# A change to a kernel

A Trainium2 kernel in raw Bass. Each change is traced through the code before it is run; then its result is given, and at the end why.

## The inputs

From the reference program:

~~~python
D_MODEL = 1024
BATCH = 1
SEQ = 512
DEPTH = 1
GRID_W = 64
N_HEADS = 8
HEAD_DIM = 64
ATTN_WIDTH = N_HEADS * HEAD_DIM
CONV_WIDTH = D_MODEL // 2
CONV_K = 3
WIN_ROWS_MAX = 8
WIN_COLS = 16
Q_COL_BLOCK = 16
KEY_COL_SPAN = 32
D_FF = 4 * D_MODEL
EPS = 1e-6
NEG_INF = -1e30
PROJ_SPLITS = [ATTN_WIDTH, ATTN_WIDTH, ATTN_WIDTH, CONV_WIDTH, CONV_WIDTH, CONV_WIDTH, D_MODEL]
PROJ_WIDTH = 3 * ATTN_WIDTH + 3 * CONV_WIDTH + 2 * D_MODEL
DEPTH_2 = 2
N_A_LAYERS = DEPTH_2 // 2
N_B_LAYERS = DEPTH_2 - N_A_LAYERS
D_FF_2 = 2816
RMS_EPS = 1e-6
RWKV_HEAD = 64
RWKV_HEADS = D_MODEL // RWKV_HEAD
DECAY_LORA = 64
AAA_LORA = 64
GATE_LORA = 128
GN_EPS = 64e-5
ATT_HEAD = 64
Q_HEADS = D_MODEL // ATT_HEAD
KV_HEADS = 4
GROUP = Q_HEADS // KV_HEADS
WINDOW = 128
BLOCK = 128
KV_WIDTH = KV_HEADS * ATT_HEAD
MASK_VALUE = -1e30
_drawn_inputs = setup_inputs
def setup_inputs(seed=0):
    out = dict(first_inputs(seed))
    for name, value in second_inputs(seed + 1).items():
        if name != "x":
            out[name + "_2"] = value
    return out
def setup_inputs(seed=0):
    import zlib
    import numpy as np
    out = dict(_drawn_inputs(seed))
    spreads = {}
    factors = {'q_norm_g': 8.0,
     'k_norm_g': 8.0,
     'rwkv_w1_2': 8.0,
     'rwkv_w2_2': 8.0,
     'rwkv_gn_b_2': 3.492,
     'attn_b_q_2': 8.0}
    for name, (base, spread) in spreads.items():
        noise = np.random.default_rng([zlib.crc32(name.encode()), seed]).standard_normal(out[name].shape)
        drawn = base * np.exp(spread * noise) if base else spread * noise
        out[name] = __import__('jax').numpy.asarray(drawn.astype(out[name].dtype))
    for name, factor in factors.items():
        out[name] = (out[name] * factor).astype(out[name].dtype)
    return out
~~~

## The kernel

This version passes the check below. Parts that the changes do not touch are left out, as marked.

~~~python
from contextlib import ExitStack
import numpy as np
from concourse import mybir
from concourse.alu_op_type import AluOpType as ALU
F32 = mybir.dt.float32
F32R = mybir.dt.float32r
ACT = mybir.ActivationFunctionType
AX_X = mybir.AxisListType.X
P = 128
T = 512
D = 1024
NT = D // P
# ... lines 13 to 48 left out
for _name, _k in [("ident", 128), ("ones", 128), ("blk64", 128), ("blk1", 128), ("sel", 128), ("mean", 1),
                  ("strict", 64), ("incl", 64), ("eye", 64), ("cen", 64), ("firstT", 64), ("first", 64),
                  ("lev0", 64), ("lev1", 64), ("lev2", 64), ("lev3", 64), ("lev4", 64), ("sinks", 16)]:
    CST[_name] = _c0
    _c0 += _k
NCST = _c0
def constants():
    c = np.zeros((P, NCST), np.float32)
    i = np.arange(P)
    c[:, CST["ident"]:CST["ident"] + 128] = np.eye(P)
# ... lines 59 to 71 left out
    c[:, CST["first"]:CST["first"] + 64] = -((r % 2 == 1) & (k == r - 1)).astype(np.float32)
    for n, s in enumerate((2, 4, 8, 16, 32)):
        c[:, CST[f"lev{n}"]:CST[f"lev{n}"] + 64] = -(((r // s) % 2 == 1) & (k // s == r // s - 1)).astype(np.float32)
    return c
def spread_rows():
    return (np.arange(16)[:, None] == np.arange(1024)[None, :] // 64).astype(np.float32)
def scan_restart():
    return np.broadcast_to((np.arange(T) % CH != 0).astype(np.float32), (P, T)).copy()
NA_CLASS = (0, 1, 1, 2)
NA_KEY0 = (0, 8, 24, 32)
def na_tables():
    r, cc = np.divmod(np.arange(P), 16)
    kr, kc = np.divmod(np.arange(256), 32)
    mask = np.zeros((P, 3, 256), np.float32)
    rel_r = kr[None, :] - r[:, None] + 7
    rel_c = np.zeros((P, 3, 256), np.int64)
    for n, j in enumerate((0, 1, 3)):
        q = 16 * j + cc
        key = NA_KEY0[j] + kc
        start = np.clip(q - 8, 0, 48)
        ok = (key[None, :] >= start[:, None]) & (key[None, :] < start[:, None] + 16)
        mask[:, n, :] = np.where(ok, 0, MASKED)
        rel_c[:, n, :] = np.clip(key[None, :] - q[:, None] + 15, 0, 30)
    return mask, rel_r, rel_c
def swa_masks():
    q, s = np.arange(P)[:, None], np.arange(256)[None, :]
    ok = (s - 128 <= q) & (s > q)
    table = np.zeros((P, 2, 257), np.float32)
    table[:, :, 0:256] = np.stack([np.where(ok & (s >= 128), 0, MASKED), np.where(ok, 0, MASKED)], 1)
    return table
def build(nc, x_in, stream, vec_in, cst_in, spread_in, restart_in, bias_in, mask_in, swa_in,
          x_out):
    ctx = ExitStack()
    with ctx:
        def sb(name, shape, dt=F32):
            return ctx.enter_context(nc.sbuf_tensor(name, shape, dt))
        def sem(name):
            return ctx.enter_context(nc.semaphore(name))
        w_raw = sb("w_raw", [P, 2, SLAB])
        w_hi = sb("w_hi", [P, 2, SLAB], F32R)
        w_lo = sb("w_lo", [P, 2, SLAB], F32R)
        x = sb("x_res", [P, NT, T])
        ybuf = sb("ybuf", [P, NT, T + 2])
        work = sb("work", [P, 24, T])
        work_r = nc.alloc_sbuf_tensor_at("work_r", [P, 24, T], F32R, offset=nc.sbuf_base - 24 * T * 4)
        scratch = sb("scratch", [P, 4, T])
        vecs = sb("vecs", [P, NVEC])
        cst = sb("cst", [P, NCST])
        gains8 = sb("gains8", [P, 1])
        b_q8 = sb("b_q8", [P, 8])
        omu = sb("omu", [P, 48])
        oma = sb("oma", [P, 8])
        small = sb("small", [P, 32])
        spare = sb("spare", [P, 2])
        area = sb("area", [P, 32, T])
        base = nc.sbuf_base - 32 * T * 4
        act_hi = nc.alloc_sbuf_tensor_at("act_hi", [P, NT, T], F32R, offset=base)
        act_lo = nc.alloc_sbuf_tensor_at("act_lo", [P, NT, T], F32R, offset=base + 8 * T * 4)
        hid_hi = nc.alloc_sbuf_tensor_at("hid_hi", [P, NT, T], F32R, offset=base + 16 * T * 4)
        hid_lo = nc.alloc_sbuf_tensor_at("hid_lo", [P, NT, T], F32R, offset=base + 24 * T * 4)
        ps = ctx.enter_context(nc.psum_tensor("ps", [P, 8, 512], F32))
        spill = nc.dram_tensor("spill", [8, P, NT, T], F32).ap()
        R_, K_, V_, LW_, A_, G_, Y_, BON_ = range(8)
        S = {n: sem(n) for n in (
            "vecs_loaded", "consts_loaded", "x_loaded", "x2_loaded", "bias_loaded", "spread_loaded", "swa_loaded", "out_stored",
            "raw0_loaded", "raw1_loaded", "hi_made", "lo_made", "slab_mm", "banks0_free", "banks1_free",
            "half_mm", "half_out", "half_sq", "hi_half", "sq_made", "sq_added", "sum_mm", "mean_made", "root_made", "diag_made", "rstd_mm", "gdiag_made", "grstd_mm",
# ... lines 139 to 145 stand in the diff
            "job_mm", "dve_jobs", "act_jobs", "pe_waited",
            "g_loaded", "g7_loaded", "gn_sq", "gn_root", "gn_affine", "gn_recip", "gn_gated", "gn_hi", "gn_lo",
        )}
        raw_loaded = (S["raw0_loaded"], S["raw1_loaded"])
        banks_free = (S["banks0_free"], S["banks1_free"])
        def c(name, a=0, n=None, p0=0, p1=P):
            n = n if n is not None else {"ident": 128, "ones": 128, "blk64": 128, "blk1": 128, "sel": 16}.get(name, 64)
            return cst[p0:p1, CST[name] + a:CST[name] + a + n]
        def vec(name, k=0):
            return vecs[:, VEC[name] + k:VEC[name] + k + 1]
        def pairs(t):
            return t[:, :, 0:T].rearrange("p (a b) t -> p a b t", b=2)
        def banks(a, n=2):
            return ps[:, a:a + n, :]
        yflat = ybuf[:].rearrange("p k t -> p (k t)")
        def qk_squares(j):
            return area[:, (16 if j < 4 else 20) + j, :]
        spread, rows16, restart = yflat[:, 0:1024], yflat[0:16, 1024:1536], yflat[:, 1536:2048]
        rows16b = scratch[0:16, 2, :]
        MIX = (1, 4, 5, 0, 2, 3)
        def u_now(k):
            return ybuf[:, k, 1:T + 1]
        sinks = cst[:, NCST - 16:NCST]
        p_buf = yflat[:, 0:2056].rearrange("p (b h k) -> p b h k", b=4, h=2)
        pt_buf = yflat[:, 2056:3080].rearrange("p (b h a k) -> p b h a k", b=2, h=2, a=2)
        swa_mask = work[:, 18:20, :].rearrange("p k t -> p (k t)")[:, 0:514].rearrange("p (b k) -> p b k", b=2)
        NEG_MAX, SUM, MAX, RECIP = 12, 16, 20, 24
        KEYS = (256, 257)
        def tiny(at, t, count=2):
            return small[:, at + 2 * (t % count):at + 2 * (t % count) + 2]
        vb_buf = scratch[:, 2, :].rearrange("p (b k) -> p b k", b=2)
        vt_buf = scratch[:, 3, :].rearrange("p (b a k) -> p b a k", b=2, a=2)
        NORMS = ["first", "mlp"]
        for f in range(4):
            NORMS += [f"ffn{f}_post"] if f == 2 else [f"ffn{f}_pre", f"ffn{f}_post"]
            if f == 0:
                NORMS += ["mixer0_pre", "mixer0_post"]
            if f == 1:
                NORMS += ["kv"]
            if f == 2:
                NORMS += ["mixer1_pre", "mixer1_post"]
        NORM = {n: i for i, n in enumerate(NORMS)}
        PRE = [n for n in NORMS if not n.endswith("post")]
        SPLIT_NO = {n: i for i, n in enumerate(n for n in PRE if n != "mixer0_pre")}
        POST_NO = {n: i for i, n in enumerate([n for n in NORMS if n.endswith("post")])}
        PRE_AFTER = {"mixer0_post": "ffn1_pre", "ffn1_post": "kv", "ffn2_post": "mixer1_pre", "mixer1_post": "ffn3_pre"}
        SPLIT_BY_POST = set(PRE_AFTER.values())
        def squares(name):
            return work[:, 0:8, :] if name == "first" else work[:, 12:20, :]
        WEIGHTS_EARLY = {n: i for i, n in enumerate(PRE_AFTER)}
        T_BEFORE = {}
        made = 0
        for n in POST_NO:
            T_BEFORE[n] = made
            made += NT // 2 if n in PRE_AFTER else NT
        AFTER_POST = {"ffn0_post": "lora", "mixer0_post": "ffn1_in0", "ffn1_post": "kv", "ffn2_post": "q2",
                      "mixer1_post": "ffn3_in0"}
        GAIN = {"first": "norm1_g", "mlp": "norm2_g", "kv": "kv_norm_g",
                "ffn0_pre": "norm_g0", "ffn0_post": "norm_g1", "mixer0_pre": "norm_g2", "mixer0_post": "norm_g3",
                "ffn1_pre": "norm_g4", "ffn1_post": "norm_g5", "ffn2_pre": "norm_g6", "ffn2_post": "norm_g7",
                "mixer1_pre": "norm_g8", "mixer1_post": "norm_g9", "ffn3_pre": "norm_g10", "ffn3_post": "norm_g11"}
        PAIR_STEPS = {}
        made = 0
        for cn in range(4):
            PAIR_STEPS[f"mlp{cn}"] = made
            made += 4
        for f in range(4):
# ... lines 213 to 216 left out
        SCORE_BANKS = (6, 0)
        TURN_BANKS = (4, 2)
        STEPS = (16, 32)
# ... lines 220 to 361 left out
        def _(pool):
# ... lines 363 to 373 left out
            def lo_by_halves(n, count):
# ... lines 375 to 378 left out
                pool.drain()
                pool.sem_inc(S["lo_made"], 1)
            def rwkv_pool():
                pool.wait_ge(S["v_spilled"], 64)
                for m in range(1, NT):
# ... lines 384 to 387 left out
                    pool.drain()
# ... lines 389 to 396 left out
                    tt(rw("dg", m).rearrange("p (n t) -> p n t", t=CH), c("eye").unsqueeze(1).broadcast_to([P, NCH, 64]),
# ... lines 398 to 402 left out
                    pool.drain()
# ... lines 404 to 409 left out
            def gated(m):
# ... lines 411 to 414 left out
                pool.drain()
                tt(work[:, m, :], work[:, m, :], gate(m), ALU.mult).then_inc(S["gn_gated"], 1)
            def softmax(a):
                g0, steps = 16 * a, STEPS[a]
                for t in range(steps):
                    if a == 0:
                        tile, j = divmod(t, 4)
                        if t >= 2:
                            pool.wait_ge(S["at_vt"], t - 1)
                        v = work[:, 8 + tile, :].rearrange("p (r c) -> p r c", c=64)[:, :, NA_KEY0[j]:NA_KEY0[j] + 32]
                        nc.gpsimd.tensor_copy(vb_buf[:, t % 2, :].rearrange("p (r c) -> p r c", c=32), v).then_inc(S["at_vblk"], 1)
                    pool.wait_ge(S["at_recip"], g0 + t + 1)
# ... lines 427 to 429 left out
                    inst.then_inc(S["at_p"], 1)
# ... lines 431 to 456 left out
        def _(pe):
            mm = nc.tensor.matmul
# ... lines 459 to 474 left out
            def product(s, m, k, hi, lo, end, begin=None):
# ... lines 476 to 478 left out
                mm(out, wh, hi[:, k, :], start=(k == 0) if begin is None else begin, stop=False)
                mm(out, wh, lo[:, k, :], start=False, stop=False)
                return mm(out, wl, hi[:, k, :], start=False, stop=end)
# ... lines 482 to 496 left out
            def eager_out(key, first, kt):
                def pair_made(k):
# ... lines 499 to 501 left out
                    elif k % 2 == 0:
# ... lines 503 to 506 left out
                if name == "first":
                    pe.wait_ge(S["consts_loaded"], 16)
                slab(first, 0, 1, hi, lo, early=lambda: sums(name), middle=lambda: spread_rms(name))
                if count > 2:
                    slabs(first, count, hi, lo, begin=1)
            def post_slabs(name, first, hi, lo, kt=8, eager=None, begin=0):
                for i in range(begin, 2):
                    for s in range(2):
                        if eager is not None and i + s == 0:
                            eager()
                        else:
                            slab(first, i, s, hi, lo, kt=kt, half=S["half_mm"] if i + s == 2 else None)
                pe.wait_ge(S["sq_added"], NORM[name] + 1)
                sum_of(name, 0, True, False)
                sum_of(name, 1, False, False)
                pe.wait_ge(S["sq_made"], 4 * NORM[name] + 4)
                sum_of(name, 7, False, True).then_inc(S["sum_mm"], 1)
                stay_warm(1)
                spread_rms(name)
                stay_warm(4)
            def stay_warm(n, bank=6):
                for _ in range(n):
                    mm(ps[:, bank, :], c("ones"), cst[:, 0:512], start=True, stop=True)
            def wide_slab(first, s, hi, lo, k0):
                slab_start(first, 0, s)
                for m in range(4):
                    for k in range(4):
                        a = k * 512 + m * 128
                        wh, wl = w_hi[:, s, a:a + 128], w_lo[:, s, a:a + 128]
                        out = ps[:, 4 * s + m, :]
                        mm(out, wh, hi[:, k0 + k, :], start=(k == 0), stop=False)
                        mm(out, wh, lo[:, k0 + k, :], start=False, stop=False)
                        inst = mm(out, wl, hi[:, k0 + k, :], start=False, stop=(k == 3))
                inst.then_inc(S["slab_mm"], 1)
            def sums(name):
                pe.wait_ge(S["sq_added"], NORM[name] + 1)
                sum_of(name, 0, True, False)
                sum_of(name, 1, False, True).then_inc(S["sum_mm"], 1)
            def sum_of(name, k, start, stop):
                for t in range(4):
                    inst = mm(ps[:, 4, t:t + 1], squares(name)[:, k, 128 * t:128 * t + 128], c("mean", n=1),
                              start=(start and t == 0), stop=stop, skip_group_check=True)
                return inst
            def spread_rms(name):
                pe.wait_ge(S["diag_made"], NORM[name] + 1)
                mm(ps[:, 5, :], c("ones"), scratch[:, 2, :], start=True, stop=True).then_inc(S["rstd_mm"], 1)
            def ffn(f):
                for cn, kt in enumerate(FFN_CHUNKS):
                    key, first = f"ffn{f}_{cn}", FIRST[f"ffn{f}_in{cn}"]
                    if cn == 0 and f != 2:
                        pre_slabs(f"ffn{f}_pre", first, kt)
                    else:
                        if cn == 0:
                            eager_slab(first, act_hi, act_lo, NT, lambda k: pe.wait_ge(S["ulo2_made"], k + 1))
                            slab(first, 0, 1, act_hi, act_lo)
                        slabs(first, kt, act_hi, act_lo, begin=1 if cn == 0 else 0)
                    if cn < 2:
                        out_slabs(key, first + kt, kt)
                    else:
                        post_slabs(f"ffn{f}_post", first + kt, hid_hi, hid_lo, kt=kt,
                                   eager=lambda: eager_out(key, first + kt, kt))
            def attention(a, q_of, k_of, v_of):
                g0, steps = 16 * a, STEPS[a]
                for t in range(steps + 4):
                    if a == 1 and t == 3:
                        pe.wait_ge(banks_free[1], FIRST["o2"] // 2)
# ... lines 573 to 582 stand in the diff
                        inst.then_inc(S["at_s"], 1)
                        if t < 4:
                            stay_warm(1, bank=5 if a else 4)
                    if 3 <= t <= steps + 2:
                        u = t - 3
                        if a == 0:
                            if u:
                                pe.wait_ge(S["at_vtok"], u)
                            pe.wait_ge(S["at_vblk"], u + 1)
                            for part in range(2):
                                inst = nc.tensor.transpose(ps[:, 5, 128 * part:128 * part + 128],
                                                           vb_buf[:, u % 2, 128 * part:128 * part + 128], c("ident"))
                            inst.then_inc(S["at_vt"], 1)
                        pe.wait_ge(S["at_p"], g0 + u + 1)
                        if u >= 2:
                            pe.wait_ge(S["at_ptsb"], g0 + u - 1)
                        for h in range(2):
                            for part in range(2):
                                inst = nc.tensor.transpose(ps[:, TURN_BANKS[u % 2], 256 * h + 128 * part:256 * h + 128 * part + 128],
                                                           p_buf[:, u % 4, h, 128 * part:128 * part + 128], c("ident"))
                        inst.then_inc(S["at_pt"], 1)
                    if t >= 4:
                        u = t - 4
                        pe.wait_ge(S["at_ptsb"], g0 + u + 1)
                        if a == 0:
                            pe.wait_ge(S["at_vtok"], u + 1)
                        if u:
                            pe.wait_ge(S["at_osb"], g0 + u)
                        for h in range(2):
                            for part in range(2):
                                v = vt_buf[:, u % 2, part, 64 * h:64 * h + 64] if a == 0 else v_of(u, h, part)
                                inst = mm(ps[64 * h:64 * h + 64, 3, 0:128], v, pt_buf[:, u % 2, h, part, :],
                                          start=(part == 0), stop=(part == 1))
                        inst.then_inc(S["at_o"], 1)
            def waited():
                pe.sem_inc(S["pe_waited"], 1)
            PRODUCTS = {"kT": ("K", "dg"), "bT": ("b", "dg"), "vT": ("v", None), "KKT": ("KK", None), "KabT": ("b", "KK"), "X": ("KK", "b"),
                        "KakT": ("K", "KK"), "RkT": ("K", "R"), "RbT": ("b", "R"), "Kv": ("KakT", "vT"), "W": ("XT", "KKT"), "U": ("XT", "Kv"),
                        "M": ("W", "bT"), "Q": ("W", "RbT"), "C": ("kT", "vT", "bT", "U"), "Yo": ("vT", "RkT", "U", "RbT")}
            def by_head(out, lhs, rhs, start=True, stop=True):
                for a in (0, 64):
                    b = a + 64
                    inst = mm(out[a:b], lhs[a:b], rhs[a:b], start=start, stop=stop)
                return inst
            def rwkv_job(kind, m):
                chunk = lambda tile, n: tile[:, 64 * n:64 * n + 64]
                if kind[0] == "S":
                    n = int(kind[1])
                    return by_head(ps[:, 7, 64 * (n % 2):64 * (n % 2) + 64], chunk(rw("M", m), n), state_of(n))
                if kind == "gs":
                    heads = c("blk64").rearrange("p (h k) -> p h k", h=2)[:, :, 0]
                    for t in range(4):
                        inst = mm(ps[:, 7, 128 + 2 * t:130 + 2 * t], gn_square[:, 128 * t:128 * t + 128], heads, start=True, stop=True)
                    return inst
                out = ps[:, BANK[kind, m], :]
                if kind == "spread":
                    return mm(out, spread[0:16, 128 * m:128 * m + 128], rows16, start=True, stop=True)
                if kind == "gx":
                    for t in range(4):
                        for h in range(2):
                            inst = mm(out[64 * h:64 * h + 64, 128 * t:128 * t + 128],
                                      gn_rstd[:, 2 * t + h:2 * t + h + 1].broadcast_to([P, 64]), c("ident"), start=True, stop=True)
                    return inst
                if kind == "bonus":
                    return mm(out, rk_sums, rw("rk", m), start=True, stop=True)
                for n in range(NCH):
                    half = out[:, 32 * n:32 * n + 32]
                    if kind[:2] == "LY":
                        inst = by_head(half, chunk(rw("KabT", m), n), before_turns(chunk(rw("X", m), n), int(kind[2])))
                    elif kind[:2] == "LX":
                        y = before_turns(chunk(rw("LY" + kind[2], m), n), int(kind[2]))
                        inst = by_head(half, chunk(rw("XT", m), n), y)
                    elif kind[:2] == "LT":
                        inst = by_head(half, chunk(rw("LY" + kind[2], m), n), after_turns(chunk(rw("XT", m), n), int(kind[2])))
                    elif kind == "y":
# ... lines 658 to 709 left out
            def kk_sums():
                for m in range(NT):
                    pe.wait_ge(S["kk_sq"], m + 1)
                    inst = mm(ps[0:16, 7, :], c("sel", 16 * m), work[:, m, :], start=(m == 0), stop=(m == NT - 1))
# ... lines 714 to 716 left out
            def qk_sums():
                for n, pair in enumerate((0, 2, 1, 3)):
                    pe.wait_ge(S["qk_sq"], n + 1)
                    for j in (2 * pair, 2 * pair + 1):
                        inst = mm(ps[0:16, 4, :], c("sel", 16 * j), qk_squares(j), start=(j == 0), stop=(j == 7))
                inst.then_inc(S["qk_sum"], 1)
            def qk_spread(j):
                if j >= 4:
                    pe.wait_ge(S["qk_done"], j - 3)
                mm(ps[:, 4 + j % 4, :], spread[0:16, 128 * j:128 * j + 128], rows16, start=True, stop=True).then_inc(S["qk_bcast"], 1)
# ... lines 727 to 739 left out
            pe.wait_ge(S["at_osb"], STEPS[0])
            pe.wait_ge(S["at_added"], STEPS[0])
# ... lines 742 to 746 left out
            def spread_again():
                pe.wait_ge(banks_free[1], FIRST["gates"] // 2)
                pe.wait_ge(S["gdiag_made"], 1)
                mm(ps[:, 5, :], c("ones"), scratch[:, 2, :], start=True, stop=True).then_inc(S["grstd_mm"], 1)
# ... lines 751 to 767 left out
            for j, (col, hi, lo) in enumerate(((0, act_hi, act_lo), (0, hid_hi, hid_lo), (128, act_hi, act_lo))):
                for k in range(NT):
# ... lines 770 to 772 left out
                    mm(ps[:, j, :], wh, hi[:, k, :], start=(k == 0), stop=False)
                    mm(ps[:, j, :], wh, lo[:, k, :], start=False, stop=False)
                    inst = mm(ps[:, j, :], wl, hi[:, k, :], start=False, stop=(k == NT - 1))
# ... lines 776 to 778 left out
            for j in range(24):
# ... lines 780 to 782 left out
                elif j >= 20:
# ... lines 784 to 787 left out
                mm(out, wh, hid_hi[:, kind, :], start=True, stop=False)
                mm(out, wh, hid_lo[:, kind, :], start=False, stop=False)
                inst = mm(out, wl, hid_hi[:, kind, :], start=False, stop=True)
# ... lines 791 to 820 left out
            for b in range(4):
                for a in range(2):
                    inst = nc.tensor.transpose(ps[:, 4 + b // 2, 256 * (b % 2) + 128 * a:256 * (b % 2) + 128 * a + 128],
                                               work[:, 22 + a, 128 * b:128 * b + 128], c("ident"))
            inst.then_inc(S["vtok_mm"], 1)
            pe.wait_ge(banks_free[0], FIRST["o2"] // 2)
            pe.wait_ge(S["vtok_out"], 1)
# ... lines 828 to 832 left out
        def _(act):
            af = nc.scalar.activation
            def hi_next(first, i, s):
# ... lines 836 to 838 left out
                nc.scalar.copy(w_hi[:, 1 - s, :], w_raw[:, 1 - s, :]).then_inc(S["hi_made"], 1)
# ... lines 840 to 895 left out
            def hid_half(key, i, s, pair=None):
                act.wait_ge(S["prod_made"], i + (PAIR_STEPS[key] + 1) if pair is None else i * 2 + (PAIR_STEPS[key] + s + 1))
                nc.scalar.copy(pairs(hid_hi)[:, i if pair is None else pair], banks(2 * s)).then_inc(S["hid_hi_made"], 1)
            def post_slabs(name, first, head=None, second=True):
# ... lines 900 to 912 left out
                if name in WEIGHTS_EARLY:
                    act.wait_ge(raw_loaded[1], (n // 2 + 1) * 16)
                    act.wait_ge(S["slab_mm"], n - 1)
                    nc.scalar.copy(w_hi[:, 1, 0:1024], w_raw[:, 1, 0:1024]).then_inc(S["hi_half"], 1)
                act.wait_ge(banks_free[1], first // 2 + 2)
                af(squares(name)[:, 7, :], ybuf[:, 7, 0:T], ACT.Square).then_inc(S["sq_made"], 1)
                if name in WEIGHTS_EARLY:
                    nc.scalar.copy(w_hi[:, 1, 1024:2048], w_raw[:, 1, 1024:2048]).then_inc(S["hi_made"], 1)
# ... lines 921 to 947 left out
            def attention(a):
                g0, steps = 16 * a, STEPS[a]
                for t in range(steps + 3):
                    if t < steps:
                        act.wait_ge(S["at_max"], g0 + t + 1)
                        if t >= 2:
                            act.wait_ge(S["at_recip"], g0 + t - 1)
# ... lines 955 to 957 left out
                        inst.then_inc(S["at_exp"], 1)
                    if a == 0 and 3 <= t <= steps + 2:
                        u = t - 3
                        act.wait_ge(S["at_vt"], u + 1)
                        if u >= 2:
                            act.wait_ge(S["at_o"], u - 1)
                        nc.scalar.copy(vt_buf[:, u % 2, :, :], ps[:, 5, 0:256].rearrange("p (a k) -> p a k", a=2)).then_inc(S["at_vtok"], 1)
                    if 3 <= t <= steps + 2:
                        u = t - 3
                        act.wait_ge(S["at_pt"], g0 + u + 1)
                        if u >= 2:
                            act.wait_ge(S["at_o"], g0 + u - 1)
                        nc.scalar.copy(pt_buf[:, u % 2, :, :, :],
                                       ps[:, TURN_BANKS[u % 2], :].rearrange("p (h a k) -> p h a k", h=2, a=2)).then_inc(S["at_ptsb"], 1)
            def mix(j, wait):
                dst = hid_hi if j in (1, 4) else act_hi
                for k in range(NT + 1):
# ... lines 975 to 981 left out
                    if k:
                        e = NT * j + k - 1
                        act.wait_ge(S["mix_made"], e + 1)
                        nc.scalar.copy(dst[:, k - 1, :], scratch[:, 2 + (k - 1) % 2, :]).then_inc(S["mix_hi"], 1)
            def rwkv_act():
# ... lines 987 to 996 left out
                nc.scalar.copy(work[64:128, 1, :], ps[64:128, 1, :])
# ... lines 998 to 1011 left out
                def keep(tiles):
                    def body(i, s):
                        nc.scalar.copy(pairs(tiles)[:, i * 2 + s], banks(2 * s)).then_inc(banks_free[s], 1)
# ... lines 1015 to 1027 left out
                for n in range(4):
# ... lines 1029 to 1048 left out
                    nc.scalar.copy(pairs(v_tiles)[:, n], banks(2 * s)).then_inc(banks_free[s], 1)
# ... lines 1050 to 1066 left out
            def rwkv_act_jobs():
                for kind, m in ORDER:
# ... lines 1069 to 1090 left out
                    if kind == "split":
                        act.wait_ge(S["gn_gated"], m + 1)
                        act.wait_ge(S["dve_jobs"], OUT["Q", NT - 2][1])
                        nc.scalar.copy(hid_hi[:, m, :], work[:, m, :]).then_inc(S["gn_hi"], 1)
# ... lines 1095 to 1100 left out
                    elif kind == "Yo":
                        inst = nc.scalar.copy(work[:, m, :], p)
                    else:
                        inst = nc.scalar.copy(rw(kind, m), p)
# ... lines 1105 to 1108 left out
            nc.scalar.copy(w_hi[:, 0, :], w_raw[:, 0, :]).then_inc(S["hi_made"], 1)
# ... lines 1110 to 1132 left out
            def branch(i, s, dst):
                nc.scalar.copy(dst[:, 4 * s:4 * s + 4], ps[:, 4 * s:4 * s + 4, :]).then_inc(banks_free[s], 1)
# ... lines 1135 to 1139 left out
            def gates_and_hi(i, s):
                gates(i + 2, s)
                act.wait_ge(S["tile_made"], i * 2 + (s + 1))
                nc.scalar.copy(pairs(hid_hi)[:, i * 2 + s], pairs(ybuf)[:, i * 2 + s]).then_inc(S["merged_hi"], 1)
# ... lines 1144 to 1170 left out
            act.wait_ge(S["vtok_mm"], 1)
            nc.scalar.copy(work[:, 16:18, :], ps[:, 4:6, :]).then_inc(S["vtok_out"], 1)
            attention(1)
            for k in range(NT):
                act.wait_ge(S["at_osb"], STEPS[0] + STEPS[1])
                nc.scalar.copy(act_hi[:, k, :], work[:, k, :]).then_inc(S["merged_hi"], 1)
# ... lines 1177 to 1188 left out
        def _(dve):
# ... lines 1190 to 1192 left out
            copy = nc.vector.tensor_copy
            def add_squares(name, n):
                sq = pairs(squares(name))
                dve.drain()
                dve.wait_ge(S["sq_made"], 4 * NORM[name] + n + 1)
                return tt(sq[:, 0], sq[:, 0], sq[:, n], ALU.add)
            def norm(name, factor=1.0, added=False, beside=lambda part: None):
# ... lines 1200 to 1209 left out
                dve.drain()
# ... lines 1211 to 1213 left out
            def diagonal(factor):
                for t in range(4):
                    inst = ts(scratch[:, 2, 128 * t:128 * t + 128], c("ident"), small[:, 8 + t:9 + t], factor, ALU.mult, ALU.mult)
# ... lines 1217 to 1236 left out
            def keep_rms():
                copy(scratch[:, 3, :], ps[:, 5, :])
                dve.drain()
            def post_slabs(name, first, body):
                for n in range(3):
                    dve.wait_ge(S["slab_mm"], first + n + 1)
                    body(slice(2 * n, 2 * n + 2), banks(2 * (n % 2))).then_inc(banks_free[n % 2], 1)
                    if n == 2:
                        add_squares(name, 1)
                dve.wait_ge(S["half_mm"], POST_NO[name] + 1)
                body(slice(6, 7), banks(2, 1)).then_inc(S["half_out"], 1)
                add_squares(name, 2)
                dve.drain()
                dve.wait_ge(S["half_sq"], POST_NO[name] + 1)
                sq = squares(name)
                tt(sq[:, 0, :], sq[:, 0, :], sq[:, 6, :], ALU.add).then_inc(S["sq_added"], 1)
                dve.wait_ge(S["slab_mm"], first + 4)
                body(slice(7, 8), banks(3, 1)).then_inc(banks_free[1], 1)
            def post(name, factor):
                norm(name, factor, added=True)
                for k in range(NT + 3):
                    if k >= 5 and k < NT and name not in AFTER_POST:
                        stt(out=ps[:, k - 5, :], in0=ybuf[:, k, 0:T], scalar=vec(GAIN[name], k), in1=ps[:, 5, :],
                            op0=ALU.mult, op1=ALU.mult)
                        dve.drain()
                        tt(x[:, k, :], ps[:, k - 5, :], x[:, k, :], ALU.add).then_inc(S["x_end"], 1)
                    elif k < NT and k % 2 and name in PRE_AFTER:
                        beside = ps[:, 2 + k // 2 % 2, :]
                        stt(out=beside, in0=ybuf[:, k, 0:T], scalar=vec(GAIN[name], k), in1=ps[:, 5, :], op0=ALU.mult, op1=ALU.mult)
                        dve.drain()
                        tt(x[:, k, :], beside, x[:, k, :], ALU.add).then_inc(S["x_beside"], 1)
                    elif k < NT:
                        stt(out=work[:, k, :], in0=ybuf[:, k, 0:T], scalar=vec(GAIN[name], k), in1=ps[:, 5, :],
                            op0=ALU.mult, op1=ALU.mult).then_inc(S["t_scaled"], 1)
                    if k >= 3 and name in PRE_AFTER:
                        lo_of_x(PRE_AFTER[name], k - 3)
            rms2 = scratch[:, 3, :].unsqueeze(1).broadcast_to([P, 2, T])
            def slabs(first, count, body):
                with dve.Fori(0, count // 2) as i:
                    for s in range(2):
                        dve.wait_ge(S["slab_mm"], i * 2 + (first + s + 1))
                        body(i, s)
            def scaled(dst, s):
                return tt(dst, banks(2 * s), rms2, ALU.mult)
            def add_to(acc):
                def body(i, s):
                    a = pairs(acc)[:, i * 2 + s]
                    tt(a, banks(2 * s), a, ALU.add).then_inc(banks_free[s], 1)
                return body
            def ffn(f):
                if f != 2:
                    pre(f"ffn{f}_pre")
                for cn, n in enumerate(FFN_CHUNKS):
                    first, key = FIRST[f"ffn{f}_in{cn}"], f"ffn{f}_{cn}"
                    with dve.Fori(0, n // 2) as i:
                        dve.drain()
                        dve.wait_ge(S["slab_mm"], i * 2 + (first + 1))
                        scaled(banks(0), 0).then_inc(S["gate_scaled"], 1)
                        dve.wait_ge(S["gate_made"], i + (GATE_STEPS[key] + 1))
                        scaled(work[:, 8:10, :], 0).then_inc(banks_free[0], 1)
                        dve.drain()
                        dve.wait_ge(S["slab_mm"], i * 2 + (first + 2))
                        tt(banks(2), banks(2), work[:, 8:10, :], ALU.mult).then_inc(S["prod_made"], 1)
                        dve.wait_ge(S["hid_hi_made"], i + (PAIR_STEPS[key] + 1))
                        tt(pairs(hid_lo)[:, i], banks(2), pairs(hid_hi)[:, i].bitcast(F32), ALU.subtract).then_inc(banks_free[1], 1)
                    first += n
                    if cn == 0:
                        slabs(first, 4, lambda i, s: copy(pairs(ybuf)[:, i * 2 + s], banks(2 * s)).then_inc(banks_free[s], 1))
                    elif cn == 1:
                        slabs(first, 4, add_to(ybuf))
                    else:
                        post_slabs(f"ffn{f}_post", first, lambda at, p: tt(ybuf[:, at, 0:T], p, ybuf[:, at, 0:T], ALU.add))
# ... lines 1309 to 1314 stand in the diff
                        if t >= 4:
                            dve.wait_ge(S["at_pt"], g0 + t - 3)
                        for h in range(2):
# ... lines 1318 to 1323 stand in the diff
                            dve.wait_ge(S["at_exp"], g0 + t - 1)
                        ts(tiny(NEG_MAX, t), tiny(MAX, t), -1.0, None, ALU.mult).then_inc(S["at_max"], 1)
                    if 1 <= t <= steps:
                        u = t - 1
                        dve.wait_ge(S["at_exp"], g0 + u + 1)
                        if u >= 4:
                            dve.wait_ge(S["at_p"], g0 + u - 3)
                        nc.vector.reciprocal(tiny(RECIP, u, 4), tiny(SUM, u)).then_inc(S["at_recip"], 1)
                    if t >= 4:
                        u = t - 4
                        tile, j = divmod(u, 4)
                        dve.wait_ge(S["at_o"], g0 + u + 1)
                        copy(work[:, tile, 128 * j:128 * j + 128], ps[:, 3, 0:128]).then_inc(S["at_osb"], 1)
            def rwkv_dve():
                dve.drain()
                ts(omu[:], vecs[:, VEC["mu0"]:VEC["mu0"] + 48], -1.0, 1.0, ALU.mult, ALU.add)
                ts(oma[:], vecs[:, VEC["k_a"]:VEC["k_a"] + 8], -1.0, 1.0, ALU.mult, ALU.add)
                norm("mixer0_pre")
                nc.vector.memset(ybuf[:, :, 0:1], 0.0)
                nc.vector.memset(work[64:128, 0, :], 0.0)
                nc.vector.memset(work[0:64, 1, :], 0.0)
                for k in range(NT):
                    stt(out=u_now(k), in0=x[:, k, :], scalar=vec(GAIN["mixer0_pre"], k), in1=ps[:, 5, :],
                        op0=ALU.mult, op1=ALU.mult).then_inc(S["u_made"], 1)
                dve.drain()
                for j in range(6):
                    hi, lo = (hid_hi, hid_lo) if j in (1, 4) else (act_hi, act_lo)
                    if j == 3:
                        dve.wait_ge(banks_free[0], FIRST["lora"] // 2 + 1)
                        copy(hid_hi[:, 0:3, :], work[:, 0:3, :])
                        dve.drain()
                        tt(hid_lo[:, 0:3, :], work[:, 0:3, :], hid_hi[:, 0:3, :].bitcast(F32), ALU.subtract).then_inc(S["lora_lo"], 1)
                        for m in range(NT):
                            if m < NT - 1:
                                dve.wait_ge(S["lora_mm"], 16 + m + 3)
                            else:
                                dve.wait_ge(S["slab_mm"], FIRST["lora"] + 2)
                            copy(work[:, 16 + m, :], ps[:, m % 4, :]).then_inc(S["lora_g_out"] if m < NT - 1 else banks_free[1], 1)
                    for k in range(NT + 1):
                        e = NT * j + k
                        if k < NT:
                            dve.wait_ge(S["t_made"], e + 1)
                            if e >= 2:
                                dve.wait_ge(S["mix_hi"], e - 1)
                                dve.wait_ge(S["mix_lo"], e - 1)
                            stt(out=scratch[:, 2 + k % 2, :], in0=ybuf[:, k, 0:T], scalar=vec(f"mu{MIX[j]}", k), in1=scratch[:, k % 2, :],
                                op0=ALU.mult, op1=ALU.add).then_inc(S["mix_made"], 1)
                        if k:
                            dve.wait_ge(S["mix_hi"], e)
                            dve.wait_ge(S["mix_made"], e)
                            tt(lo[:, k - 1, :], scratch[:, 2 + (k - 1) % 2, :], hi[:, k - 1, :].bitcast(F32), ALU.subtract).then_inc(S["mix_lo"], 1)
                dve.wait_ge(S["slab_mm"], FIRST["v"])
                nc.vector.memset(grown[:, :, 0:1], 1.0)
                dve.wait_ge(S["spilled"], 80)
                nc.vector.memset(work[:, 16:21, :], 0.0)
                dve.wait_ge(S["spread_loaded"], 48)
                scan(0)
                dve.wait_ge(S["kk_sum"], 1)
                ts(rows16, ps[0:16, 7, :], 1e-24, None, ALU.max).then_inc(S["kk_max"], 1)
                dve.wait_ge(S["kk_root"], 1)
                nc.vector.reciprocal(rows16, rows16).then_inc(S["kk_recip"], 1)
                products_0()
                rwkv_dve_jobs()
                post_slabs("mixer0_post", FIRST["rwkv_o"], lambda at, p: copy(ybuf[:, at, 0:T], p))
                post("mixer0_post", 1.0)
            def chunks(tile):
                return tile.rearrange("p (n t) -> p n t", t=CH)
            def mask(name):
                return c(name).unsqueeze(1).broadcast_to([P, NCH, 64])
# ... lines 1393 to 1397 left out
            def products_0():
# ... lines 1399 to 1402 left out
                dve.drain()
# ... lines 1404 to 1411 left out
                dve.drain()
                tt(b, kkc, in_a(0), ALU.mult)
                tt(chunks(rw("KK", 0)), chunks(kkc), grown[:, :, 0:64], ALU.mult)
                dve.drain()
                tt(b, b, cum, ALU.mult).then_inc(S["prep_done"], 1)
            def rwkv_dve_jobs():
                dve.wait_ge(S["v_spilled"], 64)
                for kind, m in ORDER[1:]:
# ... lines 1420 to 1457 left out
                    if kind == "gx":
                        w = work[:, m, :]
                        if m == NT - 1:
                            dve.drain()
                            inst = tt(w, w, p, ALU.mult)
                            dve.drain()
# ... lines 1464 to 1466 left out
                    elif kind == "spread":
                        inst = tt(kkc, kkc, p, ALU.mult)
                    elif kind == "KabT":
                        tt(chunks(rw("XT", m)), chunks(p), mask("firstT"), ALU.mult)
                        tt(chunks(rw("KabT", m)), chunks(p), mask("strict"), ALU.mult)
                        dve.drain()
                        inst = tt(chunks(rw("XT", m)), chunks(rw("XT", m)), mask("eye"), ALU.add)
                    elif kind == "X":
                        tt(chunks(rw("X", m)), chunks(p), mask("first"), ALU.mult)
                        dve.drain()
                        inst = tt(chunks(rw("X", m)), chunks(rw("X", m)), mask("eye"), ALU.add)
                    elif kind[:2] == "LY":
                        s = 2 << level
                        turns = before_turns(c(f"lev{level}"), level).unsqueeze(1).broadcast_to([P, NCH, 32 // s, s])
                        y = rw(kind, m).rearrange("p (n a b s) -> p n a b s", n=NCH, b=2, s=s)[:, :, :, 0, :]
                        inst = tt(y, p[:, 0:256].rearrange("p (n a s) -> p n a s", n=NCH, s=s), turns, ALU.mult)
                    elif kind[:2] == "LX":
                        x_even = before_turns(rw("X", m), level)
                        inst = tt(x_even, half, x_even, ALU.add)
                    elif kind[:2] == "LT":
                        x_odd = after_turns(rw("XT", m), level)
                        inst = tt(x_odd, half, x_odd, ALU.add)
                    elif kind == "M":
                        inst = tt(rw("M", m), rw("dg", m), p, ALU.subtract)
                    elif kind == "Q":
                        inst = tt(rw("Q", m), rw("R", m), p, ALU.subtract)
                    elif kind == "y":
                        dve.wait_ge(S["act_jobs"], OUT["Yo", m][1])
                        inst = tt(work[:, m, 64:T], p[:, 64:T], work[:, m, 64:T], ALU.add)
                    elif kind == "bonus":
# ... lines 1497 to 1518 left out
            tt(na_bias, na_bias, na_mask.unsqueeze(1).broadcast_to([P, 8, 768]), ALU.add)
            for s in range(2):
# ... lines 1521 to 1523 left out
                dve.drain()
                tt(z, scratch[:, 0:2, :], z, ALU.mult)
                dve.drain()
            def conv(j):
                z = ybuf[:, 4 + j, :]
                ts(area[:, 16 + j, :], z[:, 0:T], vec("conv_w", j), None, ALU.mult)
                dve.drain()
                for n in (1, 2):
                    stt(out=area[:, 16 + j, :], in0=z[:, n:n + T], scalar=vec("conv_w", 4 * n + j), in1=area[:, 16 + j, :],
                        op0=ALU.mult, op1=ALU.add)
                    dve.drain()
# ... lines 1535 to 1543 left out
            dve.drain()
            copy(hid_hi[:, 4:8, :], area[:, 16:20, :])
            dve.drain()
# ... lines 1547 to 1554 left out
            dve.drain()
# ... lines 1556 to 1559 left out
            for j in range(8):
# ... lines 1561 to 1563 left out
                if j < 4:
# ... lines 1565 to 1567 left out
                    dve.drain()
# ... lines 1569 to 1577 left out
            dve.wait_ge(S["at_osb"], STEPS[0])
            for j in range(4):
                o = work[:, j, :].rearrange("p (j r c) -> p r j c", j=4, r=8)
                copy(hid_hi[:, j, :].rearrange("p (r j c) -> p r j c", j=4, r=8), o)
            dve.drain()
# ... lines 1583 to 1591 left out
            for n, acc in enumerate((ybuf, work)):
                with dve.Fori(0, 2) as i:
                    for s in range(2):
                        dve.drain()
# ... lines 1596 to 1600 left out
                        if n == 1:
                            dve.drain()
# ... lines 1603 to 1607 left out
            for cn in range(4):
                def relu2(i, s):
                    stt(out=work[:, 8:10, :], in0=banks(2 * s), scalar=0.0, in1=rms2, op0=ALU.max, op1=ALU.mult)
                    dve.drain()
                    tt(banks(2 * s), banks(2 * s), work[:, 8:10, :], ALU.mult)
                    dve.drain()
# ... lines 1614 to 1617 left out
                    dve.drain()
# ... lines 1619 to 1624 left out
            def biased(dst, b, s):
                scaled(dst, s)
                dve.drain()
                return tt(dst, dst, b.unsqueeze(2).broadcast_to([P, 2, T]), ALU.add)
# ... lines 1629 to 1634 left out
            with dve.Fori(0, 2) as i:
                for s in range(2):
# ... lines 1637 to 1639 left out
                    dve.drain()
                    b = b_q8[:].rearrange("p (a b) -> p a b", b=2)[:, i * 2 + s]
                    tt(q, q, b.unsqueeze(2).broadcast_to([P, 2, T]), ALU.add).then_inc(banks_free[s], 1)
            dve.wait_ge(S["swa_loaded"], 16)
            attention(1, lambda t: swa_mask[:, min(t % 4, 1), :].unsqueeze(1).broadcast_to([P, 2, 257]))
# ... lines 1645 to 1647 left out
            def with_b_o(at, p):
                b = vecs[:, VEC["b_o"] + at.start:VEC["b_o"] + at.stop]
                return tt(ybuf[:, at, 0:T], p, b.unsqueeze(2).broadcast_to([P, at.stop - at.start, T]), ALU.add)
# ... lines 1651 to 1723 left out
~~~

## The check

Each version is built for the chip and then run in the instruction-level simulator with its race detector on. The run must end, and the outputs must be finite and agree with the reference within bounds. A version can fail by a data race, a semaphore race, a deadlock, NaN or inf, wrong values, a read of memory that it has not written, or a refusal by the build. The simulator fills memory that was never written with NaN and refuses most reads of bytes that still belong to an earlier tile.

## Change 1, to the kernel above

~~~diff
--- before.py
+++ after.py
@@ -139,7 +139,7 @@
             "u_made", "uhi_made", "ulo_made", "uhi2_made", "ulo2_made", "t_scaled", "x_made", "x_end", "x_beside", "spare_set",
             "gate_scaled", "gate_made", "prod_made", "hid_hi_made", "sig_made", "tile_made", "merged_hi", "merged_made", "branch_made", "conv_done",
             "qk_sq", "qk_sum", "qk_mean", "qk_root", "qk_recip", "qk_bcast", "qk_done",
-            "at_s", "at_added", "at_max", "at_exp", "at_recip", "at_p", "at_pt", "at_ptsb", "at_vblk", "at_vt", "at_vtok", "at_o", "at_osb", "vtok_mm", "vtok_out",
+            "at_s", "at_added", "at_max", "at_exp", "at_recip", "at_p", "at_pt", "at_ptsb", "at_vblk", "at_vt", "at_vtok", "at_o", "at_osb", "at_sink", "vtok_mm", "vtok_out",
             "t_made", "mix_made", "mix_hi", "mix_lo", "lora_mm", "lora_lo", "lora_out", "lora_g_out", "spilled",
             "v_spilled", "lw_loaded", "a_loaded", "r_loaded", "k_loaded", "v_loaded", "kk_sq", "kk_sum", "kk_max", "kk_root", "kk_recip",
             "cum_made", "kkc_made", "at_made", "grown_made", "inv_made", "rkw_made", "rk_made", "prep_done",
@@ -573,10 +573,10 @@
                     if t < steps:
                         if t >= 2:
                             pe.wait_ge(S["at_added"], g0 + t - 1)
+                        elif a == 1:
+                            pe.wait_ge(S["at_sink"], t + 1)
                         for h in range(2):
                             out = ps[:, SCORE_BANKS[t % 2] + h, :]
-                            if a == 1 and t % 4 < 2:
-                                mm(out[:, 256:257], c("ident"), sinks[:, 2 * (t // 4) + h:2 * (t // 4) + h + 1], start=True, stop=True)
                             for part, keys in enumerate(k_of(t, h)):
                                 n = 256 // len(k_of(t, h))
                                 inst = mm(out[:, n * part:n * part + n], q_of(t, h), keys, start=True, stop=True)
@@ -1309,6 +1309,12 @@
                 post(f"ffn{f}_post", 0.5)
             def attention(a, heads_bias):
                 g0, steps = 16 * a, STEPS[a]
+                def sinks_of(t):
+                    b = SCORE_BANKS[t % 2]
+                    return copy(ps[:, b:b + 2, 256:257], sinks[:, 2 * (t // 4):2 * (t // 4) + 2].unsqueeze(2))
+                if a == 1:
+                    for t in range(2):
+                        sinks_of(t).then_inc(S["at_sink"], 1)
                 for t in range(steps + 4):
                     if t < steps:
                         dve.wait_ge(S["at_s"], g0 + t + 1)
@@ -1318,6 +1324,9 @@
                             inst = nc.vector.tensor_tensor_reduce(p_buf[:, t % 4, h, 0:KEYS[a]], ps[:, SCORE_BANKS[t % 2] + h, 0:KEYS[a]],
                                                                   heads_bias(t)[:, h, :], 1.0, 2 * MASKED, ALU.add, ALU.max,
                                                                   tiny(MAX, t)[:, h:h + 1])
+                        if a == 1 and t + 2 < steps and (t + 2) % 4 < 2:
+                            dve.drain()
+                            inst = sinks_of(t + 2)
                         inst.then_inc(S["at_added"], 1)
                         dve.drain()
                         if t >= 2:
~~~

### Trace

1. The diff, hunk by hunk.
- Hunk 1 adds the semaphore `at_sink`.
- Hunk 2 (TensorE `attention`) adds `pe.wait_ge(S["at_sink"], t + 1)` for `a == 1`, t = 0, 1. It removes the `ident` × `sinks` matmul into `out[:, 256:257]` of banks `SCORE_BANKS[t % 2] + h`.
- Hunk 3 (VectorE `attention`) defines `sinks_of(t)`, a copy from `sinks` into `ps[:, b:b + 2, 256:257]`. It issues two such copies before the loop for `a == 1`, each incrementing `at_sink`.
- Hunk 4 (VectorE loop) adds `dve.drain()` and `sinks_of(t + 2)` after the two reduces on some trips. On those trips `at_added` moves onto the copy.

2. Operands. `sinks = cst[:, NCST - 16:NCST]` is [128, 16] fp32. A slice of two columns with `.unsqueeze(2)` is [128, 2, 1], and the destination `ps[:, b:b + 2, 256:257]` is [128, 2, 1] fp32. The Trainium skill, "PSUM — Partial Sum Buffer", allows VectorE writes of 4-byte dtypes to PSUM. The step of 512 elements moves to the next bank of the same partition, which is the intended target. With `SCORE_BANKS = (6, 0)`, even t writes banks 6, 7 and odd t writes banks 0, 1. The operands are legal. The removed matmul read the same `sinks` bytes at the same phase, and an identity matmul delivers the same values as the copy.

3. Which sink each trip reads, with `STEPS[1] = 32` and `KEYS[1] = 257`.
- Prologue: `sinks_of(0)` puts columns 0, 1 in banks 6, 7, and `sinks_of(1)` puts columns 0, 1 in banks 0, 1. Trips 0 to 3 need pair `t // 4 = 0`.
- t = 0, 1: `(t + 2) % 4` is 2, 3, so there is no copy.
- t = 2: `sinks_of(4)`, banks 6, 7, columns 2, 3. t = 3: `sinks_of(5)`, banks 0, 1, columns 2, 3.
- t = 14, 15: `sinks_of(16)`, `sinks_of(17)`, columns 8, 9.
- t = 26, 27: `sinks_of(28)`, `sinks_of(29)`, columns 14, 15.
- t = 30, 31: `t + 2 < steps` fails, so no slice runs past column 15.
Each trip finds its own pair in column 256.

4. Does column 256 survive the score matmuls with `start=True`? They write columns 0 to 255. The same skill page states that the first-matmul flag clears the written bits of the bank and leaves the data, which stays readable by VectorE. No matmul targets column 256 any more. `stay_warm(1, bank=5)`, the turn banks (4, 2) and the output bank 3 are all other banks, so the value is kept for both of its readers.

5. In-loop ordering of the copy.
- Against the reduce of trip t on the same banks: `dve.drain()` stands between them.
- Against the score matmuls of trip t: `dve.wait_ge(S["at_s"], g0 + t + 1)` has passed.
- Against the matmuls of trip t + 2: TensorE waits for `at_added >= g0 + (t + 2) - 1`. For t = 2 that is 19, the value set by `sinks_of(4)` (16 + 3).
- Against the reduce of trip t + 2: `dve.drain()` follows the increment.
`at_added` still gains one per trip and ends at 48. The increment still implies that both reduces are complete.

6. `at_sink` and progress. It goes 1, 2 from one engine and is waited at 1 (t = 0) and 2 (t = 1). The first copy covers banks 6, 7 and the second banks 0, 1, matching the two trips. The copies follow `dve.wait_ge(S["swa_loaded"], 16)` and need nothing from TensorE's attention, so no cycle forms. The reduce at t = 0 waits for `at_s >= 17`, which follows the `at_sink` wait on TensorE, so the copy is complete before it is read.

7. Are banks 0, 1 free when `sinks_of(1)` writes? The score matmuls were guarded by `pe.wait_ge(banks_free[0], FIRST["o2"] // 2)`. The preceding VectorE loop ends its trips with `tt(q, q, ...).then_inc(banks_free[s], 1)`, so VectorE itself posts that release, after a `dve.drain()`. The slab matmuls that filled banks 0, 1 are consumed in this loop. The reading lines, 1637 to 1639, are left out. On the printed lines VectorE is the last user of these banks before its copy.

8. Are banks 6, 7 free when `sinks_of(0)` writes? The removed matmul stood behind this TensorE sequence:
- transposes into `ps[:, 4 + b // 2, ...]`, which are banks 4, 5, ending in `vtok_mm`;
- `pe.wait_ge(banks_free[0], ...)`;
- `pe.wait_ge(S["vtok_out"], 1)`.
ScalarE's `nc.scalar.copy(work[:, 16:18, :], ps[:, 4:6, :])` reads banks 4, 5 only, so the missing `vtok_out` wait on VectorE does not concern banks 6, 7.

9. The earlier users of banks 6, 7 on TensorE. `stay_warm(n, bank=6)` writes all 512 columns of bank 6, column 256 included, and increments no semaphore. The old sink matmul was ordered behind it by matmul program order, and the new copy is on another engine. The latest printed calls with the default bank are `stay_warm(1)`, `spread_rms(name)`, `stay_warm(4)` in `post_slabs`. By `AFTER_POST`, `ffn2_post` is followed by the `q2` slabs. Is the final `stay_warm(4)` ordered before the copy? The Trainium skill, "TensorE: Matmul & The Clock Gate", states that matmuls start and end in program order. The `q2` slab matmuls come later on TensorE, and VectorE evacuates them in the `b_q8` loop before `attention(1, ...)`. Completion of a `q2` slab therefore implies completion of those warm-up matmuls. The `slab_mm` wait of that loop lies in lines 1637 to 1639, left out; the loop's `banks_free[s]` increments mark it as the consumer.

10. Between the last `q2` slab and the first scores, the printed TensorE lines touch banks 4, 5 only. Lines 791 to 820 and 828 to 832 are left out. Regular slabs are read through `banks(2 * s)`, banks 0 to 3. `wide_slab` uses `ps[:, 4 * s + m, :]`, reaching banks 6, 7, but its printed consumer `branch` belongs to the first block. No printed ScalarE line reads banks 0, 1, 6 or 7 in this window.

11. Removed waits. The deleted block held only a matmul, with no wait and no increment. `at_s` still rides on the last score matmul.

12. Weighing. Indices, values, counts and in-loop ordering all close on printed lines. The riskiest new access is the prologue copy `sinks_of(0)` into banks 6, 7, together with `sinks_of(1)` into banks 0, 1, since neither has a wait of its own on TensorE. Backward they are covered by the drained `b_q8` loop that ends in `.then_inc(banks_free[s], 1)`, which follows the `q2` slabs and hence the last printed `stay_warm(4)`. Forward they are covered by `pe.wait_ge(S["at_sink"], t + 1)`. A bank conflict from an unprinted use of bank 6 or 7 would be the first fault if one exists, but the printed lines show none. The forecast is a pass.

Verdict before the run: it passes the check (chance of passing: 72 in 100).

### Result

The version passed the check.

## Why change 1 passed

A near version failed with a data race:

~~~text
PsumBankConflict: PSUM bank conflict (core 0): PE WRITE(ps) and the earlier DVE WRITE(ps) both use PSUM bank 6, partitions 0-31, and nothing orders them: the earlier instruction is DVE instruction #1114 and engine PE is only synchronized with DVE instructions through #1111.
Prior Instruction I-20508 : DVE TensorCopy wait:S[swa_loaded]>=16 out=[dt.float32@ps_set+3328:[[4096, 128], [512, 2]]] in=[dt.float32@cst_set+1345:[[1361, 128], [1, 2]]] 
[cut]
~~~

From that version to this one:

~~~diff
--- before.py
+++ after.py
@@ -140,5 +140,5 @@
             "gate_scaled", "gate_made", "prod_made", "hid_hi_made", "sig_made", "tile_made", "merged_hi", "merged_made", "branch_made", "conv_done",
             "qk_sq", "qk_sum", "qk_mean", "qk_root", "qk_recip", "qk_bcast", "qk_done",
-            "at_s", "at_added", "at_max", "at_exp", "at_recip", "at_p", "at_pt", "at_ptsb", "at_vblk", "at_vt", "at_vtok", "at_o", "at_osb", "vtok_mm", "vtok_out",
+            "at_s", "at_added", "at_max", "at_exp", "at_recip", "at_p", "at_pt", "at_ptsb", "at_vblk", "at_vt", "at_vtok", "at_o", "at_osb", "at_sink", "vtok_mm", "vtok_out",
             "t_made", "mix_made", "mix_hi", "mix_lo", "lora_mm", "lora_lo", "lora_out", "lora_g_out", "spilled",
             "v_spilled", "lw_loaded", "a_loaded", "r_loaded", "k_loaded", "v_loaded", "kk_sq", "kk_sum", "kk_max", "kk_root", "kk_recip",
@@ -574,4 +574,6 @@
                         if t >= 2:
                             pe.wait_ge(S["at_added"], g0 + t - 1)
+                        elif a == 1:
+                            pe.wait_ge(S["at_sink"], t + 1)
                         for h in range(2):
                             out = ps[:, SCORE_BANKS[t % 2] + h, :]
@@ -1308,9 +1310,12 @@
             def attention(a, heads_bias):
                 g0, steps = 16 * a, STEPS[a]
+                def sinks_of(t):
+                    b = SCORE_BANKS[t % 2]
+                    return copy(ps[:, b:b + 2, 256:257], sinks[:, 2 * (t // 4):2 * (t // 4) + 2].unsqueeze(2))
+                if a == 1:
+                    for t in range(2):
+                        sinks_of(t).then_inc(S["at_sink"], 1)
                 for t in range(steps + 4):
                     if t < steps:
-                        if a == 1 and t % 4 < 2:
-                            copy(ps[:, SCORE_BANKS[t % 2]:SCORE_BANKS[t % 2] + 2, 256:257], sinks[:, 2 * (t // 4):2 * (t // 4) + 2].unsqueeze(2))
-                            dve.drain()
                         dve.wait_ge(S["at_s"], g0 + t + 1)
                         if t >= 4:
@@ -1320,4 +1325,7 @@
                                                                   heads_bias(t)[:, h, :], 1.0, 2 * MASKED, ALU.add, ALU.max,
                                                                   tiny(MAX, t)[:, h:h + 1])
+                        if a == 1 and t + 2 < steps and (t + 2) % 4 < 2:
+                            dve.drain()
+                            inst = sinks_of(t + 2)
                         inst.then_inc(S["at_added"], 1)
                         dve.drain()
~~~

The easiest break was between VectorE's sink copy into column 256 and TensorE's score matmuls into columns 0 to 255 of the same bank. The Trainium skill, "PSUM — Partial Sum Buffer", states that two engines must be ordered per bank and quadrant even at disjoint columns, and the message applies the same rule.

The message shows the near version's first copy: `ps_set+3328` is 6 × 512 + 256, `cst_set+1345` is the first `sinks` column, and its wait is `swa_loaded`. That version's TensorE had no wait for this copy, so it was synchronized only through #1111 while the copy was #1114. The PE write is likely the first score matmul into bank 6; its line is cut.

This version closes the pair with `sinks_of(t).then_inc(S["at_sink"], 1)` and `pe.wait_ge(S["at_sink"], t + 1)`.

Later copies moved behind the reduces and carry `at_added`. `sinks_of(4)` sets 19, the value trip 4 waits for. In the near version those copies came after that increment, likely a second conflict (not run). The old sink matmul needed no semaphore against the score matmuls because it shared TensorE's order. Behaviour on the chip: not run.

The trace in hindsight. Step 6 decided it by pairing each prologue copy with its `at_sink` wait, and the near version's message shows the first of these copies, into bank 6, unordered. Step 5 closed the in-loop copies; 19 and 48 recount correctly. The trace never stated that disjoint columns of one bank conflict, which is the rule that makes both waits necessary.

Steps 7 and 9 rested on left-out lines for the slab waits of the `b_q8` loop. Step 10 rested on left-out TensorE lines and guessed that `branch` is the consumer of `wide_slab`. The pass settles, for the simulator only, that no earlier use of banks 0, 1, 6 or 7 is unordered against the prologue copies.

To carry over. When a write into a PSUM bank moves from TensorE to VectorE, check that a semaphore orders it against the matmuls into that bank before and after it, even at other columns. Check the first trips separately, because the loop's steady wait (`if t >= 2`) does not cover them.
